# A change to a kernel

A Trainium2 kernel in raw Bass. Each change is traced through the code before it is run; then its result is given, and at the end why.

## The inputs

From the reference program:

~~~python
D_MODEL = 1024
BATCH = 1
SEQ = 512
DEPTH = 2
MIX_WIDTH = D_MODEL
MLA_WIDTH = D_MODEL // 2
SGU_WIDTH = D_MODEL // 4
POOL_WIDTH = D_MODEL // 4
MLA_HEADS = 4
V_HEAD = MLA_WIDTH // MLA_HEADS
QK_NOPE = 64
QK_ROPE = 32
QK_HEAD = QK_NOPE + QK_ROPE
Q_LORA = D_MODEL // 4
KV_LORA = D_MODEL // 8
ROPE_THETA = 10000.0
Q_BLOCK = 128
SGU_HEADS = 4
SGU_HEAD_DIM = SGU_WIDTH // SGU_HEADS
CHUNK = 128
POOL_WINDOWS = (2, 4, 8, 16)
POOL_GROUPS = len(POOL_WINDOWS)
POOL_GROUP_DIM = POOL_WIDTH // POOL_GROUPS
IN_WIDTH = Q_LORA + KV_LORA + QK_ROPE + 2 * SGU_WIDTH + POOL_WIDTH
FFN_HIDDEN = -(-8 * D_MODEL // (3 * 256)) * 256
EPS = 1e-6
HG_HEADS = 4
HG_HEAD_DIM = 128
HG_DIM = HG_HEADS * HG_HEAD_DIM
GLA_HEADS = 4
GLA_DK = 64
GLA_DV = 128
GLA_KDIM = GLA_HEADS * GLA_DK
GLA_VDIM = GLA_HEADS * GLA_DV
GLA_RANK = 16
GLA_TAU = 16.0
LA_CHUNK = 64
NSA_HEADS = 8
NSA_KV_GROUPS = 2
NSA_REP = NSA_HEADS // NSA_KV_GROUPS
NSA_DH = 64
NSA_DIM = NSA_HEADS * NSA_DH
SLC_BLK = 64
def setup_inputs(seed=0):
    out = dict(first_inputs(seed))
    for name, value in second_inputs(seed + 1).items():
        if name != "x":
            out[name + "_2"] = value
    return out
def setup_inputs(seed=0):
    import zlib
    import numpy as np
    out = dict(_drawn_inputs(seed))
    spreads = {}
    factors = {'g_mix_norm': 3.57,
     'g_q_lat': 8.0,
     'g_kv_lat': 4.229,
     'g_q_head': 7.56,
     'g_k_head': 8.0,
     'g_sgu_v': 26.944,
     'b_spatial': 8.0,
     'g_out_mla': 6.026,
     'g_out_sgu': 8.0,
     'g_out_pool': 8.0,
     'g_ffn_norm': 6.457,
     'norm1_g_2': 4.216,
     'hg_lb_2': 8.0,
     'hg_norm_g_2': 44.994,
     'gla_b_2': 4.319,
     'gla_norm_g_2': 43.733,
     'cmp_pos_k_2': 157.688,
     'cmp_pos_v_2': 123.098,
     'cmp_w1_k_2': 10.016,
     'cmp_w2_k_2': 9.751,
     'norm2_g_2': 19.251,
     'final_norm_g_2': 25.788,
     'cmp_w1_v_2': 2.724}
    for name, (base, spread) in spreads.items():
        noise = np.random.default_rng([zlib.crc32(name.encode()), seed]).standard_normal(out[name].shape)
        drawn = base * np.exp(spread * noise) if base else spread * noise
        out[name] = __import__('jax').numpy.asarray(drawn.astype(out[name].dtype))
    for name, factor in factors.items():
        out[name] = (out[name] * factor).astype(out[name].dtype)
    return out
~~~

## The kernel

This version passes the check below. Parts that the changes do not touch are left out, as marked.

~~~python
import math
from contextlib import ExitStack
import numpy as np
# ... lines 4 to 9 stand in the diff
ALU = mybir.AluOpType
AX_X = mybir.AxisListType.X
P = 128
T = 512
NT = T // P
D = 1024
ND = D // P
LAYERS = 2
EPS = 1e-6
NEG = -1e30
TILE = 1024
RING = 3
FB = 22
MIX1_TILES = 21
MIX2_TILES = 87
FFN_TILES = 3 * FB
PER1 = MIX1_TILES + FFN_TILES
PER2 = MIX2_TILES + FFN_TILES
BASE2 = LAYERS * PER1
ALL_TILES = LAYERS * (PER1 + PER2)
NCMP = T // 16 - 1
LEVELS = [1, 2, 4, 8, 16, 32, 64]
HEADS1, QK1, NOPE1 = 4, 96, 64
def columns(spec):
    out, at = {}, 0
    for name, n in spec:
        out[name] = slice(at, at + n)
        at += n
    return out, at
CONST, NCONST = columns([
    ("ident", P), ("ones", P), ("negdiag", P), ("rot2", P), ("rot1", QK1), ("causalT", P),
    ("levels", 8 * P), ("cos2", T), ("sin2", T), ("negcmp", NT * NCMP), ("invcount", 32), ("invwin", 2),
    ("invfreq", 1), ("eps", 1), ("eps96", 1), ("validcmp", NT), ("lb", 8), ("gfinal", ND)])
PAR1, NPAR1 = columns([
    ("g_in", ND), ("g_q", 2), ("g_kv", 1), ("g_qh", 1), ("g_kh", 1), ("pool_scale", 2), ("g_out", ND),
    ("g_ffn", ND), ("g_sgu", 256), ("w_sp", 4 * P), ("b_sp", 2 * T), ("w_pool", 256)])
PAR2, NPAR2 = columns([
    ("g_in", ND), ("g_hg", 4), ("gla_b", 2), ("g_gla", 4), ("g_ffn", ND), ("w_gla", 256),
    ("pos_k", 16), ("pos_v", 16), ("w2_k", P), ("w2_v", 64)])
NPAR = max(NPAR1, NPAR2)
class Signal:
    def __init__(self, sem, per, start=0):
        self.sem, self.per, self.start = sem, per, start
    def __call__(self, n, k):
        return self.sem, n * self.per + (self.start + k)
def build(nc, xT, pos, wstream, params, const, outT):
    ctx = ExitStack()
    with ctx:
        def sb(name, shape, dt=F32):
            return ctx.enter_context(nc.sbuf_tensor(name, shape, dt))
# ... lines 60 to 74 stand in the diff
        def view(off, *dims):
            n = int(np.prod(dims))
            assert off + n <= ARENA, (off, dims)
            a = arena[:, off:off + n]
            if len(dims) == 1:
                return a
# ... lines 81 to 88 stand in the diff
        ST = [view(W0 + 2048 * i, 4, T) for i in range(2)]
        PS0 = [0, P, 3 * P, 6 * P]
        PT0 = [0, 4 * P, 7 * P, 9 * P]
        sq = view(W0 + 5120, 2, T)
        m1, m1_at = {}, {}
        at = 0
        for name, dims in [("qlat", (2, T)), ("kvlat", (T,)), ("krope", (T,)), ("u", (2, T)), ("v", (NT, 256)),
                           ("pin", (2, T + 16)), ("win_a", (T + 16,)), ("win_b", (T + 16,)), ("qh", (4, T)),
                           ("kh", (4, T)), ("V", (NT, T)), ("mix", (ND, T)), ("sqlat", (3, T)),
                           ("cos", (T,)), ("sin", (T,)), ("ta", (T,)), ("tb", (T,)), ("sqkr", (T,)), ("win_m", (2, T))]:
            m1[name] = view(at, *dims)
            m1_at[name] = at
            at += int(np.prod(dims))
        assert at <= W0, at
        m2 = {}
        at = 0
        for name, dims in [("hq", (4, T)), ("hk", (4, T)), ("hlf", (4, T)), ("hv", (NT, T)), ("hy", (4, T)),
                           ("gq", (2, T)), ("gk", (2, T)), ("glf", (2, T)), ("gv", (NT, T)), ("gy", (4, T)),
                           ("nq", (4, T)), ("ck", (2, T)), ("cv", (2, T)), ("ks", (2, T)), ("kw", (2, T)),
                           ("nv", (NT, 256)), ("gate", (NT, 24)), ("hid", (124,)), ("kc", (62,)), ("vc", (128,)),
                           ]:
            m2[name] = view(at, *dims)
            at += int(np.prod(dims))
        assert at <= W0, at
        at = W0 + 6144
# ... lines 114 to 129 stand in the diff
        s_pos = ctx.enter_context(nc.semaphore("positions_loaded"))
        s_par = signal("params_loaded", 16)
        s_init = ctx.enter_context(nc.semaphore("vector_setup"))
        s_rope = ctx.enter_context(nc.semaphore("rope_angles"))
# ... lines 134 to 137 left out
        n_ss = signal("norm_sum", 1)
        n_ln = signal("norm_log", 1)
        n_rs = signal("norm_rstd", 1)
        h_ready = signal("h_block_ready", ND, 1)
# ... lines 142 to 148 stand in the diff
        lat_ss = signal("latent_sum", 2)
        lat_ln = signal("latent_log", 2)
        lat_rs = signal("latent_rstd", 2)
        lat_n = signal("latent_normed", 3)
# ... lines 153 to 179 left out
        wo_mm = signal("w_out_product", ND)
# ... lines 181 to 202 left out
        ln_x0 = signal("lin_suffix_zeroed", 6)
# ... lines 204 to 247 left out
        block = ctx.enter_context(nc.Block())
# ... lines 249 to 273 left out
        order = [("hf", 4, 0), ("glr", 1, 4), ("ngate", 1, 4), ("hq", 4, 5), ("hog", 4, 9), ("gog", 4, 13),
                 ("hi", 4, 17), ("gdec", 2, None), ("gk", 2, 21), ("gq", 2, 23), ("gv", 4, 25), ("nq", 4, 29),
# ... lines 276 to 285 left out
        def tile_in(l, base, per, t):
            return slot[t % RING], l * (16 * per // RING) + 16 * ((base + t) // RING + 1)
        FREE1 = [(z_mm, k) for k in (1, 2, 3, 4, 5, 6, 7, 8, 9, 10, 14, 22)] + \
                [(wo_mm, j + 1) for j in range(ND)] + ["pad"]
# ... lines 290 to 294 left out
        FREE2 += [(wo_mm, j + 1) for j in range(ND)]
        assert len(FREE1) == MIX1_TILES and len(FREE2) == MIX2_TILES, (len(FREE1), len(FREE2))
        @block.sync
        def _(sp):
            def load(t, r):
                sp.dma_start(ring[:, r, :],
                             wstream[bass.ds(t, 1)].rearrange("a p n -> p (a n)")).then_inc(slot[r], 16)
            def layer(l, nf, base, per, free):
                mix = len(free)
                sp.wait_ge(*h_ready(2 * nf, 0))
# ... lines 305 to 335 stand in the diff
            with sp.Fori(0, LAYERS) as l:
                layer(l, l, 0, PER1, FREE1)
            with sp.Fori(0, LAYERS) as l:
                layer(l, l + LAYERS, BASE2, PER2, FREE2)
            sp.wait_ge(*h_ready(8, ND))
            sp.dma_start(outT, h[:, :, :].rearrange("p a t -> p (a t)")).then_inc(s_out, 16)
            sp.wait_ge(s_out, 16)
        @block.tensor
        def _(pe):
            def product(out, lhsT, rhs, start=True, stop=True):
                return pe.matmul(out, lhsT, rhs, start=start, stop=stop)
            def norm(n):
                for j in range(ND):
                    pe.wait_ge(*n_sq(n, j + 1))
                    last = product(bank[0][:, :], C("ones"), h[:, j, :], j == 0, j == ND - 1)
                last.then_inc(n_ss.sem, 1)
            def wide(out, r, rhs, n=ND, cols=P):
                for k in range(n):
                    last = product(out, ring[:, r, k * P:k * P + cols], rhs[:, k, :], k == 0, k == n - 1)
                return last
            def token_major(out, r, first=0, cols=P):
                for m in range(NT):
                    for k in range(ND):
# ... lines 359 to 395 stand in the diff
            def scores(s, l, u, q, k):
                for t in range(NT):
                    if u > 0:
                        pe.wait_ge(*s["exped"](l, NT * (u - 1) + t + 1))
                    b = bank[3 + t]
                    product(b[:, 0:(t + 1) * P], q[:, t * P:t * P + P], k[:, 0:(t + 1) * P], True, False)
                    product(b[:, t * P:(t + 1) * P], C("ident"), C("negdiag"), False, True)\
                        .then_inc(s["scores"].sem, 1)
            def turn_and_pv(s, l, u, v, out, bank_free, first, more):
                pe.wait_ge(*s["scaled"](l, NT * (u + 1)))
                for st in range(NT):
# ... lines 407 to 410 left out
                    for t in range(st, NT):
                        off = PS0[t] + st * P
                        last = pe.transpose(b[:, (t - st) * P:(t - st + 1) * P],
                                            prob[:, u % 2, off:off + P], C("ident"))
# ... lines 415 to 417 left out
                for st in range(NT):
                    pe.wait_ge(*s["turned_out"](l, NT * u + st + 1))
                    last = product(out[:, st * P:T], v(st), probT[:, u % 2, PT0[st]:PT0[st] + (NT - st) * P],
                                   first and st == 0, (not more) and st == NT - 1)
                return last
            def mixer1(l):
                def z_wait(g, tile=None):
                    if tile is not None:
                        pe.wait_ge(*tile_in(l, 0, PER1, tile))
# ... lines 427 to 435 left out
                pe.wait_ge(*h_ready(2 * l, ND))
                for g in range(4):
                    z_wait(g, g)
                    wide(bank[g % 3][:, :], g % RING, h).then_inc(z_mm.sem, 1)
                for c in range(2):
                    z_wait(4 + c, 4 + c)
                    token_major(bank[(4 + c) % 3], (4 + c) % RING).then_inc(z_mm.sem, 1)
                    lat_sum(c)
                for g in range(6, 10):
                    z_wait(g, g)
                    wide(bank[g % 3][:, :], g % RING, h).then_inc(z_mm.sem, 1)
                def head(i):
# ... lines 448 to 450 left out
                    if i < 4:
                        pe.wait_ge(*lat_n(l, 2))
                        for c in range(2):
                            at = c * 384 + i * QK1
                            last = product(b[0:QK1, :], ring[:, 10 % RING, at:at + QK1], m1["qlat"][:, c, :],
                                           c == 0, c == 1)
                    else:
                        pe.wait_ge(*lat_n(l, 3))
                        at = (i - 4) * NOPE1
# ... lines 460 to 475 left out
                def rotate(i):
# ... lines 477 to 480 left out
                    product(bank[5 + i % 2][0:QK1, :], C("rot1", slice(0, QK1)), hv).then_inc(hd_rot.sem, 1)
# ... lines 482 to 489 left out
                for m in range(NT):
                    z_wait(18 + m)
                    product(bank[(18 + m) % 3][:, :], m1["kvlat"][:, m * P:m * P + P],
                            ring[:, 11 % RING, 256:768]).then_inc(z_mm.sem, 1)
# ... lines 494 to 506 left out
                for b in range(2):
                    pe.wait_ge(*pl_m(l, b + 1))
                    product(bank[5 + b][:, :], par[:, PAR1["w_pool"]][:, b * P:b * P + P],
                            m1["win_m"][:, b, :]).then_inc(pl_mm.sem, 1)
# ... lines 511 to 535 left out
            def mixer2(l):
                def project(key):
# ... lines 538 to 545 left out
                    elif name == "glr":
                        pe.wait_ge(*tile_in(l, BASE2, PER2, tile))
# ... lines 548 to 550 left out
                    elif name in ("hi", "gv", "nv"):
                        pe.wait_ge(*tile_in(l, BASE2, PER2, tile + i))
                        last = token_major(b, (tile + i) % RING)
                    else:
                        pe.wait_ge(*tile_in(l, BASE2, PER2, tile + i))
                        last = wide(b[:, :], (tile + i) % RING, h)
                    last.then_inc(y_mm.sem, 1)
                pe.wait_ge(*h_ready(4 + 2 * l, ND))
# ... lines 559 to 605 left out
                for i in range(7):
                    if i >= 2:
                        pe.wait_ge(*rp_u(l, i - 1))
                    product(bank[i % 2][:, :], C("rot2"), raw_block(i)).then_inc(rp_mm.sem, 1)
                pe.wait_ge(*ln_st(l, 80))
                for kv, (data, done, posn, b1, b2) in enumerate(((m2["ck"], rp_o(l, 8), "pos_k", 4, 5),
                                                                 (m2["cv"], cv_o(l, 3), "pos_v", 6, 3))):
                    pe.wait_ge(*done)
                    for half in range(2):
                        t = 39 + 2 * kv + half
                        pe.wait_ge(*tile_in(l, BASE2, PER2, t))
# ... lines 617 to 624 left out
                product(bank[0][:, 0:62], par[:, PAR2["w2_k"]], m2["hid"][:, 0:62]).then_inc(cc_mm.sem, 1)
# ... lines 626 to 654 left out
                for u in range(17):
# ... lines 656 to 660 left out
                    if u >= 1:
# ... lines 662 to 664 left out
                        at = 128 * win + 64 * (hd // 4)
# ... lines 666 to 672 left out
                with pe.Fori(0, 4) as it:
                    for r in range(6):
# ... lines 675 to 677 left out
                        sem, v = tile_in(l, BASE2, PER2, 43 + r)
                        pe.wait_ge(sem, v + it * 48)
                        pe.wait_ge(mg_s.sem, l * 24 + it * 6 + (mg_s.start + r - 2))
                        wide(bank[r % 3][:, :], (43 + r) % RING, h).then_inc(mg_mm.sem, 1)
                    for r in range(6):
                        sem, v = tile_in(l, BASE2, PER2, 49 + r // 2)
# ... lines 684 to 686 left out
                        for c in range(4):
                            at = (r % 2) * 512 + c * P
                            last = product(bank[3 + r % 3][:, :], ring[:, (49 + r // 2) % RING, at:at + P],
# ... lines 690 to 692 left out
                w_out(l + LAYERS, m2["m"], l, BASE2, PER2, 79)
            def lin_pv(l, head):
# ... lines 695 to 697 left out
                else:
                    pe.wait_ge(*y_out(l, Y["hi", 3][0] + 1))
                if head >= 4:
                    pe.wait_ge(*y_out(l, Y["gv", 3][0] + 1))
                for st in range(NT):
                    last = product(bank[7][:, st * P:T], lin_value(head, st), ST[head % 2][:, st, st * P:T],
                                   st == 0, st == NT - 1)
                last.then_inc(ln_pv.sem, 1)
            def lin_sum(l, head):
# ... lines 707 to 724 stand in the diff
                return C(name, rows)
            def rsqrt(out_i, psum, rows, scale, eps_name, ln_sig, ln_at, rs_sig, rs_free):
                sc.activation(lnv[rows, out_i, :], psum[rows, :], ACT.Ln, bias=eps(rows, eps_name), scale=scale)\
                    .then_inc(ln_sig.sem, 1)
# ... lines 729 to 731 left out
                sc.activation(rstd[rows, out_i, :], lnv[rows, out_i, :], ACT.Exp, scale=-0.5)\
                    .then_inc(rs_sig.sem, 1)
            ALL = slice(0, P)
            def norm(n):
                for j in range(ND):
                    sc.wait_ge(*x_ready(n, j + 1))
                    sc.activation(h[:, j, :], x[:, j, :], ACT.Square).then_inc(n_sq.sem, 1)
# ... lines 739 to 744 stand in the diff
                    sc.activation(sil[:, r, :], bank[r][:, :], ACT.Silu).then_inc(silu.sem, 1)
                with sc.Fori(0, 7) as it:
                    for r in range(3):
                        gate(r, r, it)
                gate(FB - 1, 0, 0)
# ... lines 750 to 758 left out
            def turned_copies(s, l, u):
                if u >= 2:
                    sc.wait_ge(*s["pv"](l, u - 1))
                for st in range(NT):
                    c = NT * u + st
                    sc.wait_ge(*s["turned"](l, c + 1))
                    sc.activation(probT[:, u % 2, PT0[st]:PT0[st] + (NT - st) * P],
                                  bank[(7, 2)[c % 2]][:, 0:(NT - st) * P], ACT.Copy).then_inc(s["turned_out"].sem, 1)
            def mixer1(l):
# ... lines 768 to 770 left out
                for g in range(3):
# ... lines 772 to 774 left out
                    sc.activation(dst, bank[g][:, :], ACT.Copy).then_inc(z_out.sem, 1)
                sc.wait_ge(*z_mm(l, 4))
                sc.activation(m1["sqkr"][64:96, :], bank[0][64:96, :], ACT.Square).then_inc(hd_sq.sem, 1)
                sc.activation(m1["krope"][64:96, :], bank[0][64:96, :], ACT.Copy).then_inc(z_out.sem, 1)
# ... lines 779 to 784 left out
                for g in range(6, 10):
                    sc.wait_ge(*z_mm(l, g + 1))
                    dst = m1["u"][:, g - 6, :] if g < 8 else m1["pin"][:, g - 8, 16:16 + T]
                    sc.activation(dst, bank[g % 3][:, :], ACT.Copy).then_inc(z_out.sem, 1)
# ... lines 789 to 809 left out
                for m in range(NT):
                    sc.wait_ge(*z_mm(l, 19 + m))
                    sc.activation(m1["V"][:, m, :], bank[(18 + m) % 3][:, :], ACT.Copy).then_inc(z_out.sem, 1)
                for b in range(2):
                    sc.wait_ge(*sg_g(l, b + 1))
                    sc.activation(h[:, 4 + b, :], m1["mix"][:, 4 + b, :], ACT.Square).then_inc(mx_sq.sem, 1)
# ... lines 816 to 827 left out
                for u in range(HEADS1 + 1):
                    if u < HEADS1:
                        exps(at1, l, u)
                    if u >= 1:
# ... lines 832 to 835 left out
                        sc.activation(m1["mix"][:, w, :], bank[w % 2][:, :], ACT.Copy).then_inc(o1_out.sem, 1)
                mix_rstd(2)
            def mixer2(l):
# ... lines 839 to 880 left out
                def out_copy(hd):
# ... lines 882 to 886 left out
                    sc.activation(m2["ob"][:, hd % 2, :], bank[7][:, :], ACT.Copy).then_inc(lo_o.sem, 1)
# ... lines 888 to 921 left out
                for kv, (b1, b2) in enumerate(((4, 5), (6, 3))):
                    sc.wait_ge(*ch_mm(l, 2 * kv + 2))
                    sc.activation(small[:, 40 + kv:41 + kv], bank[b2][:, 0:1], ACT.Copy).then_inc(ch_b.sem, 1)
# ... lines 925 to 928 left out
                sc.activation(m2["kc"], bank[0][:, 0:62], ACT.Copy).then_inc(cc_o.sem, 1)
                sc.wait_ge(*cc_mm(l, 2))
                sc.activation(m2["vc"][0:NCMP, :], bank[1][0:NCMP, 0:P], ACT.Copy).then_inc(cc_o.sem, 1)
                for hd in range(9):
                    if hd < 8:
                        sc.wait_ge(*cs_d(l, hd + 1))
                        sc.activation(cm[:, hd % 2, :], cm[:, hd % 2, :], ACT.Exp).then_inc(cs_e.sem, 1)
# ... lines 936 to 954 left out
            sc.wait_ge(s_const, 16)
            sc.sem_inc(silu.sem, silu.start)
            sc.sem_inc(mg_s.sem, mg_s.start)
            R1 = slice(64, 96)
            sc.wait_ge(s_rope, 9)
            sc.activation(m1["cos"][R1, :], m1["sin"][R1, :], ACT.Sin, scale=0.5).then_inc(s_ropea, 1)
            sc.wait_ge(s_ropea, 1)
            sc.activation(m1["sin"][R1, :], m1["sin"][R1, :], ACT.Sin).then_inc(s_ropea, 1)
            sc.wait_ge(lb_s, 3)
            sc.activation(lbt[:, 0:8], lbt[:, 0:8], ACT.Exp).then_inc(lb_e, 1)
            with sc.Fori(0, LAYERS) as l:
                norm(2 * l)
                mixer1(l)
                norm(2 * l + 1)
                ffn(l)
            with sc.Fori(0, LAYERS) as l:
                norm(2 * l + 4)
                mixer2(l)
                norm(2 * l + 5)
                ffn(l + LAYERS)
            norm(8)
        @block.vector
        def _(ve):
            def mul(out, a, b):
                return ve.tensor_tensor(out, a, b, ALU.mult)
            def add(out, a, b):
                return ve.tensor_tensor(out, a, b, ALU.add)
            def norm(n, nf, gains):
                ve.wait_ge(*n_rs(n, 1))
                if nf is not None:
                    ve.wait_ge(*s_par(nf, 16))
# ... lines 986 to 998 stand in the diff
                hidden(FB - 1, 0, 0)
                ve.wait_ge(*down_mm(nf, FB))
                for j in range(ND):
                    add(x[:, j, :], x[:, j, :], bank[j][:, :]).then_inc(x_ready.sem, 1)
            def w_out(nf):
                for j in range(ND):
                    ve.wait_ge(*wo_mm(nf, j + 1))
# ... lines 1006 to 1012 left out
            def scale(s, l, u, gates):
# ... lines 1014 to 1018 left out
                if gates is not None:
                    mul(inv, inv, gates).then_inc(s["gated"].sem, 1)
                    ve.wait_ge(*s["gated"](l, u + 1))
                for t in range(NT):
                    v = prob[:, u % 2, PS0[t]:PS0[t] + (t + 1) * P]
                    ve.tensor_scalar(v, v, small[:, 32 + c + t:33 + c + t], None, ALU.mult)\
                        .then_inc(s["scaled"].sem, 1)
            def mixer1(l):
                def gain(name, j, rows=slice(0, P)):
# ... lines 1028 to 1041 left out
                mul(sgt, m1["v"], m1["v"]).then_inc(sg_q.sem, 1)
                ve.wait_ge(*sg_q(l, 1))
                ve.tensor_reduce(small[:, 0:4], sgt, AX_X, ALU.add).then_inc(sg_ss.sem, 1)
                for hd in range(4):
                    w = par[:, PAR1["w_sp"]][:, hd * P:hd * P + P]
                    mul(w, w, C("causalT")).then_inc(sg_w.sem, 1)
# ... lines 1048 to 1058 left out
                def head_rope(i):
# ... lines 1060 to 1064 left out
                    mul(m1["tb"][r1, :], bank[5 + i % 2][r1, :], m1["sin"][r1, :]).then_inc(hd_t.sem, 1)
                    mul(v, v, m1["cos"][r1, :]).then_inc(hd_t.sem, 1)
                    ve.wait_ge(*hd_t(l, 2 * i + 2))
                    add(v, v, m1["tb"][r1, :]).then_inc(hd_r.sem, 1)
# ... lines 1069 to 1074 left out
                for m in range(NT):
                    ve.scalar_tensor_tensor(m1["v"][:, m, :], m1["v"][:, m, :], small[:, 8 + m:9 + m],
                                            par[:, PAR1["g_sgu"]], ALU.mult, ALU.mult).then_inc(sg_v.sem, 1)
# ... lines 1078 to 1084 left out
                low, high = slice(0, 64), slice(64, P)
# ... lines 1086 to 1099 left out
                    step(ve.scalar_tensor_tensor(m1["win_m"][:, b, :], B[:, 16:W], C("invwin")[:, b:b + 1],
                                                 p_[:, 16:W], ALU.mult, ALU.subtract))
                    step(mul(A[:, 0:16], B[:, 16:32], C("invcount")[:, 16 * b:16 * b + 16]))
                    ve.tensor_tensor(m1["win_m"][:, b, 0:16], A[:, 0:16], p_[:, 16:32], ALU.subtract)\
                        .then_inc(pl_m.sem, 1)
                assert steps[0] == pw.per, steps[0]
                for b in range(2):
                    ve.wait_ge(*sg_mm(l, b + 1))
                    v = m1["mix"][:, 4 + b, :]
                    add(v, bank[3 + b][:, :], par[:, PAR1["b_sp"]][:, b * T:b * T + T]).then_inc(sg_z.sem, 1)
                    ve.wait_ge(*sg_z(l, b + 1))
                    mul(v, v, m1["u"][:, b, :]).then_inc(sg_g.sem, 1)
# ... lines 1112 to 1128 left out
            def mixer2(l):
# ... lines 1130 to 1133 left out
                for i in range(4):
# ... lines 1135 to 1137 left out
                    ve.tensor_scalar(kk, kk, om, None, ALU.mult).then_inc(hf_k.sem, 1)
                    ve.tensor_scalar(f, f, om, lb, ALU.mult, ALU.add).then_inc(hf_m.sem, 1)
                    ve.wait_ge(*hf_m(l, i + 1))
                    ve.tensor_scalar(f, f, 1e-19, None, ALU.max).then_inc(hf_f.sem, 1)
                for i in range(2):
# ... lines 1143 to 1147 left out
                    ve.tensor_scalar(f, f, 1 / 16, None, ALU.mult).then_inc(gl_f.sem, 1)
                def place(v, group0, heads):
                    for n, (hd, _, _) in enumerate(heads):
# ... lines 1151 to 1158 left out
                        if v < 8:
                            mask = C("levels")[:, v * P:v * P + P].unsqueeze(1).broadcast_to([P, NT, P])
                            src = b[:, :].rearrange("p (a b) -> p a b", a=NT)
                            if v == 0:
                                last = mul(diag4(hd % 2), src, mask)
# ... lines 1164 to 1166 left out
                        elif v == 8:
# ... lines 1168 to 1173 left out
                def lin_out(hd):
# ... lines 1175 to 1177 left out
                    g = par[:, PAR2["g_hg" if hd < 4 else "g_gla"]][:, hd % 4:hd % 4 + 1]
                    ve.scalar_tensor_tensor(o, o, g, rstd[:, hd % 2, :], ALU.mult, ALU.mult).then_inc(lo_n.sem, 1)
                    ve.wait_ge(*lo_n(l, hd + 1))
                    y = lin_gate(hd)
                    mul(y, y, o).then_inc(lo_y.sem, 1)
                group0 = 0
                for u, q, k, lf, heads in LIN:
                    X = m2["X"]
                    if u >= 4:
                        for hd, _, _ in LIN[u - 1][4]:
                            lin_out(hd)
                    ve.memset(X, 0.0).then_inc(ln_x0.sem, 1)
                    for v in range(1, 10):
                        m = 1 << (v - 1)
                        qo, ko = qsl[:, v % 2, :], ksl[:, v % 2, :]
                        ve.wait_ge(*ln_e(l, 9 * u + v))
                        if v == 1 and u >= 4:
                            ve.wait_ge(*y_out(l, Y["gq", u - 4][0] + 1))
                        elif v == 1:
                            ve.wait_ge(*y_out(l, Y["hq", u][0] + 1))
                        mul(halves(qo, m, 1), halves(q, m, 1), compact(m2["Eq"], m)).then_inc(ln_q.sem, 1)
                        if v >= 2:
                            ve.wait_ge(*ln_f(l, 8 * u + v - 1))
                            mul(halves(ko, m, 0), halves(k, m, 0), compact(m2["Ek"], m)).then_inc(ln_k.sem, 1)
                        if v <= 8:
                            if v == 1:
                                ve.wait_ge(*ln_x0(l, u + 1))
                            else:
                                ve.wait_ge(*ln_p(l, 8 * u + v - 1))
                            add(halves(X, m, 0), halves(X, m, 0), ends(lf, m, 1)).then_inc(ln_x.sem, 1)
                            ve.wait_ge(*ln_x(l, 8 * u + v))
                            add(halves(lf, m, 1), halves(lf, m, 1), ends(lf, m, 0)).then_inc(ln_p.sem, 1)
                        place(v - 1, group0, heads)
                        if 0 < u < 4 and v == 6:
                            lin_out(u - 1)
                    place(9, group0, heads)
                    group0 += 10 * len(heads)
                for hd, _, _ in LIN[-1][4]:
                    lin_out(hd)
                for i in range(7):
# ... lines 1218 to 1220 left out
                    mul(ropes, bank[i % 2][:, :], C("sin2")).then_inc(rp_u.sem, 1)
                    mul(ropec, raw_block(i), C("cos2")).then_inc(rp_t.sem, 1)
# ... lines 1223 to 1227 left out
                    dst = (m2["ck"], m2["ks"], m2["kw"])[i - 4]
                    for g in range(2):
                        src = slice(64 * g, 64 * g + 64)
# ... lines 1231 to 1240 left out
                for hd in range(8):
# ... lines 1242 to 1245 left out
                    add(cm[:, hd % 2, :], bank[2 + hd % 2][:, 0:NT * NCMP], C("negcmp")).then_inc(cs_m.sem, 1)
# ... lines 1247 to 1249 left out
                    ve.tensor_tensor(c, c, per_tile(small[:, 44:48]), ALU.subtract).then_inc(cs_d.sem, 1)
# ... lines 1251 to 1255 left out
                    mul(small[:, 52:56], small[:, 52:56], C("validcmp")).then_inc(cs_v.sem, 1)
                    ve.wait_ge(*cs_v(l, hd + 1))
                    mul(small[:, 52:56], small[:, 52:56], m2["gate"][:, :, 3 * hd]).then_inc(cs_g.sem, 1)
                    ve.wait_ge(*cs_g(l, hd + 1))
                    mul(c, c, per_tile(small[:, 52:56])).then_inc(cs_p.sem, 1)
# ... lines 1261 to 1266 left out
                with ve.Fori(0, 4) as it:
                    for r in range(6):
# ... lines 1269 to 1271 left out
                        m = m2["m"][:, bass.ds(it * 2 + j, 1), :].rearrange("p a t -> p (a t)")
                        out = (m, ropec, ropes)[b]
                        mul(out, m2["sig"][:, r, :], bank[3 + r % 3][:, :]).then_inc(br_m.sem, 1)
# ... lines 1275 to 1281 left out
                w_out(l + LAYERS)
            ve.sem_inc(act_ready.sem, act_ready.start)
            ve.sem_inc(br_m.sem, br_m.start)
            ve.sem_inc(h_ready.sem, h_ready.start)
            ve.wait_ge(s_x0, 16)
            for j in range(ND):
                ve.tensor_copy(x[:, j, :], arena[:, j * T:(j + 1) * T]).then_inc(x_ready.sem, 1)
            ve.memset(qsl[:, :, :], 0.0).then_inc(s_init, 1)
            ve.memset(ksl[:, :, :], 0.0).then_inc(s_init, 1)
            ve.wait_ge(s_init, 2)
            R1 = slice(64, 96)
            ang, turns, pf = m1["sin"][R1, :], m1["cos"][R1, :], m1["tb"][R1, :]
            ve.wait_ge(s_const, 16)
            ve.wait_ge(s_pos, 16)
            k = [0]
            def step(i):
                k[0] += 1
                i.then_inc(s_rope, 1)
                ve.wait_ge(s_rope, k[0])
            step(ve.tensor_copy(pf, m1["ta"][R1, :].bitcast(I32)))
            step(ve.tensor_scalar(ang, pf, C("invfreq", R1), None, ALU.mult))
            step(ve.tensor_scalar(turns, ang, 1 / (2 * math.pi), 12582912.0, ALU.mult, ALU.add))
            step(ve.tensor_scalar(turns, turns, 12582912.0, None, ALU.subtract))
            for part in TWO_PI_PARTS:
                step(ve.scalar_tensor_tensor(ang, turns, -part, ang, ALU.mult, ALU.add))
            step(ve.tensor_scalar(ang, ang, 3.1415925, -3.1415925, ALU.min, ALU.max))
            a, b = C("lb")[:, 0:4], C("lb")[:, 4:8]
            ve.tensor_tensor(lbt[:, 8:12], a, b, ALU.max).then_inc(lb_s, 1)
            ve.wait_ge(lb_s, 1)
            ve.tensor_tensor(lbt[:, 0:4], a, lbt[:, 8:12], ALU.subtract).then_inc(lb_s, 1)
            ve.tensor_tensor(lbt[:, 4:8], b, lbt[:, 8:12], ALU.subtract).then_inc(lb_s, 1)
# ... lines 1313 to 1318 left out
            lb_step(add(lbt[:, 8:12], lbt[:, 0:4], lbt[:, 4:8]))
            lb_step(ve.reciprocal(lbt[:, 12:16], lbt[:, 8:12]))
            lb_step(mul(lbt[:, 0:4], lbt[:, 0:4], lbt[:, 12:16]))
            lb_step(mul(lbt[:, 4:8], lbt[:, 4:8], lbt[:, 12:16]))
            lb_step(add(lbt[:, 8:12], lbt[:, 0:4], lbt[:, 4:8]))
            lb_step(ve.tensor_tensor(lbt[:, 16:20], lbt[:, 0:4], lbt[:, 0:4], ALU.subtract))
            lb_step(ve.tensor_tensor(lbt[:, 20:24], lbt[:, 8:12], lbt[:, 0:4], ALU.subtract))
            lb_step(ve.tensor_scalar(lbt[:, 24:32], lbt[:, 16:24], -1.0, 1.0, ALU.mult, ALU.add))
            ve.wait_ge(s_ropea, 2)
            step(mul(turns, turns, turns))
            step(ve.tensor_scalar(turns, turns, -2.0, 1.0, ALU.mult, ALU.add))
# ... lines 1330 to 1341 stand in the diff
    out, rest = [], 2 * math.pi
    for _ in range(4):
        e = math.floor(math.log2(rest))
        q = 2.0 ** (e - 7)
# ... lines 1346 to 1349 left out
def constants(hg_lb, final_norm_g):
# ... lines 1351 to 1353 left out
    c[:, CONST["ones"]] = 1
# ... lines 1355 to 1357 left out
    for m in range(P):
        if m % 64 < 8:
            rot[m + 8, m] = -1
        elif m % 64 < 16:
# ... lines 1362 to 1375 left out
    cos, sin = np.ones((P, T)), np.zeros((P, T))
# ... lines 1377 to 1419 left out
def stream2(w_in, w1_k, w1_v, branches, w_out, gate, up, down):
    sizes = dict(hq=512, hf=512, hi=512, hog=512, gq=256, gk=256, gv=512, glr=16, gog=512, nq=512, nkc=128,
                 nvc=128, nks=128, nvs=128, nkw=128, nvw=128, ngate=24, mgate=3072)
    s, at = {}, 0
# ... lines 1424 to 1493 left out
~~~

## The check

Each version is built for the chip and then run in the instruction-level simulator with its race detector on. The run must end, and the outputs must be finite and agree with the reference within bounds. A version can fail by a data race, a semaphore race, a deadlock, NaN or inf, wrong values, a read of memory that it has not written, or a refusal by the build. The simulator fills memory that was never written with NaN and refuses most reads of bytes that still belong to an earlier tile.

## Change 1, to the kernel above

~~~diff
--- before.py
+++ after.py
@@ -4,6 +4,7 @@
 import concourse.bass as bass
 from concourse import mybir
 F32 = mybir.dt.float32
+F32R = mybir.dt.float32r
 I32 = mybir.dt.int32
 U32 = mybir.dt.uint32
 ACT = mybir.ActivationFunctionType
@@ -60,15 +61,26 @@
         def signal(name, per, start=0):
             return Signal(ctx.enter_context(nc.semaphore(name)), per, start)
         x = sb("x", [P, ND, T])
-        h = sb("h", [P, ND, T])
         ring = sb("ring", [P, RING, TILE])
         cst = sb("cst", [P, NCONST])
         par = sb("par", [P, NPAR])
         lnv = sb("lnv", [P, 2, T])
         rstd = sb("rstd", [P, 2, T])
         small = sb("small", [P, 64])
+        cm = sb("cm", [P, 2, NT * NCMP])
+        lbt = sb("lbt", [P, 40])
+        rope2 = sb("rope2", [P, 2, T])
         ARENA = 33200
-        arena = sb("arena", [P, ARENA])
+        with nc.sbuf_tensor("h", [P, ND, T], F32) as h, nc.sbuf_tensor("arena", [P, ARENA], F32) as arena:
+            pass
+        h_hi = sb("h_hi", [P, ND, T], F32R)
+        act_hi = sb("act_hi", [P, FB, T], F32R)
+        act_lo = sb("act_lo", [P, FB, T], F32R)
+        sil = sb("sil", [P, 3, T])
+        h_lo = sb("h_lo", [P, ND, T], F32R)
+        sb("arena_gap", [P, ARENA - (2 * FB + 3 + ND) * T - 4 * TILE])
+        w_hi = sb("w_hi", [P, 2, TILE], F32R)
+        w_lo = sb("w_lo", [P, 2, TILE], F32R)
         bank = [ctx.enter_context(nc.psum_tensor(f"bank{i}", [P, T], F32)) for i in range(8)]
         def C(name, rows=slice(0, P)):
             return cst[rows, CONST[name]]
@@ -81,8 +93,6 @@
             if len(dims) == 2:
                 return a.rearrange("p (a b) -> p a b", a=dims[0])
             return a.rearrange("p (a b c) -> p a b c", a=dims[0], b=dims[1])
-        act = view(0, FB, T)
-        sil = view(FB * T, 3, T)
         W0 = 25000
         prob = view(W0, 2, 1280)
         probT = view(W0 + 2560, 2, 1280)
@@ -114,16 +124,13 @@
         for name, dims in [("X", (T,)), ("Eq", (256,)), ("Ek", (256,)), ("ob", (2, T))]:
             m2[name] = view(at, *dims)
             at += int(np.prod(dims))
-        rope2 = sb("rope2", [P, 2, T])
         ropec, ropes = rope2[:, 0, :], rope2[:, 1, :]
         ksl = rope2
         qsl = view(W0 + 4096, 2, T)
-        cm = sb("cm", [P, 2, NT * NCMP])
         m2["cmpT"] = view(0, 8, T)
         m2["m"] = view(0, ND, T)
         m2["sig"] = view(4096, 6, T)
         sgt = view(m1_at["ta"], NT, 256)
-        lbt = sb("lbt", [P, 40])
         slot = [ctx.enter_context(nc.semaphore(f"weights_in_slot{r}")) for r in range(RING)]
         s_const = ctx.enter_context(nc.semaphore("constants_loaded"))
         s_x0 = ctx.enter_context(nc.semaphore("x_loaded"))
@@ -142,7 +149,13 @@
         gu_mm = signal("gate_up_product", 2 * FB)
         silu = signal("gate_silu", FB, 3)
         act_ready = signal("ffn_hidden_ready", FB, 3)
-        down_mm = signal("down_tile_done", FB, RING)
+        down_mm = signal("down_tile_done", FB)
+        act_v = signal("ffn_hidden_value", FB)
+        act_h = signal("ffn_hidden_high", FB)
+        h_v = signal("ffn_input_value", ND)
+        h_h = signal("ffn_input_high", ND)
+        w_h = signal("weight_tile_high", FFN_TILES)
+        w_split = signal("weight_tile_split", FFN_TILES, RING)
         z_mm = signal("z1_product", 22)
         z_out = signal("z1_copied", 22)
         z_sq = signal("z1_squares", 3)
@@ -305,31 +318,22 @@
                 sp.dma_start(par[:, :], params[bass.ds(nf, 1)].rearrange("a p n -> p (a n)")).then_inc(s_par.sem, 16)
                 def wait_product(t):
                     if t < 0:
-                        sp.wait_ge(*down_mm(nf, t + 1))
+                        sp.wait_ge(*w_split(nf, t + 1))
                     elif t < mix:
                         if free[t] == "pad":
                             sp.wait_ge(*tile_in(l, base, per, t))
                         else:
                             sem, k = free[t]
                             sp.wait_ge(*sem(nf if sem is wo_mm else l, k))
-                    elif t < mix + 2 * FB:
-                        sp.wait_ge(*gu_mm(nf, t - mix + 1))
                     else:
-                        sp.wait_ge(*down_mm(nf, t - mix - 2 * FB + 1))
+                        sp.wait_ge(*w_split(nf, t - mix + 1))
                 for t in range(mix + 2 * RING):
                     wait_product(t - RING)
                     load(l * per + (base + t), t % RING)
-                with sp.Fori(1, 7) as it:
+                with sp.Fori(1, 11) as it:
                     for r in range(6):
-                        sp.wait_ge(gu_mm.sem, nf * gu_mm.per + it * 6 + (r - RING + 1))
+                        sp.wait_ge(w_split.sem, nf * FFN_TILES + it * 6 + (w_split.start + r - RING + 1))
                         load(l * per + it * 6 + (base + mix + r), r % RING)
-                for t in range(mix + 42, mix + 48):
-                    wait_product(t - RING)
-                    load(l * per + (base + t), t % RING)
-                with sp.Fori(0, 6) as it:
-                    for r in range(RING):
-                        sp.wait_ge(down_mm.sem, nf * down_mm.per + it * RING + (down_mm.start + 2 + r))
-                        load(l * per + it * RING + (base + mix + 48 + r), r)
             sp.dma_start(cst[:, :], const).then_inc(s_const, 16)
             sp.dma_start(arena[:, 0:ND * T], xT).then_inc(s_x0, 16)
             sp.dma_start(m1["ta"].bitcast(I32), pos).then_inc(s_pos, 16)
@@ -359,37 +363,44 @@
                         last = product(out[:, m * cols:(m + 1) * cols], h[:, k, m * P:m * P + P],
                                        ring[:, r, k * P + first:k * P + first + cols], k == 0, k == ND - 1)
                 return last
+            def halves_product(out, w, k, hi, lo, start, stop):
+                ks = slice(k * P, k * P + P)
+                product(out, w_hi[:, w, ks], hi, start, False)
+                product(out, w_hi[:, w, ks], lo, False, False)
+                return product(out, w_lo[:, w, ks], hi, False, stop)
             def w_out(nf, rhs, l, base, per, tile):
                 for j in range(ND):
                     pe.wait_ge(*tile_in(l, base, per, tile + j))
                     wide(bank[j][:, :], (tile + j) % RING, rhs).then_inc(wo_mm.sem, 1)
-            def ffn(nf, norm_pass, l, base, per, mix):
+            def ffn(nf, norm_pass):
                 def gate_up(g, r, it):
                     for w, (banks, used) in enumerate(((bank[0:3], silu), (bank[3:6], act_ready))):
-                        t = 2 * r + w
-                        sem, v = tile_in(l, base, per, mix + 2 * g + w)
-                        pe.wait_ge(sem, v + it * 32)
+                        pe.wait_ge(w_split.sem, nf * FFN_TILES + it * 6 + (w_split.start + 2 * g + w + 1))
                         pe.wait_ge(used.sem, nf * FB + it * RING + (used.start + g - 2))
-                        wide(banks[r][:, :], t % RING, h).then_inc(gu_mm.sem, 1)
+                        for k in range(ND):
+                            if r == 0 and w == 0:
+                                pe.wait_ge(*h_ready(norm_pass, k + 1))
+                            last = halves_product(banks[r][:, :], w, k, h_hi[:, k, :], h_lo[:, k, :],
+                                                  k == 0, k == ND - 1)
+                        last.then_inc(gu_mm.sem, 1)
                 with pe.Fori(0, 7) as it:
                     for r in range(3):
-                        if r == 0:
-                            pe.wait_ge(*h_ready(norm_pass, ND))
                         gate_up(r, r, it)
                 gate_up(FB - 1, 0, 0)
                 def down(d, it, first=False, last=False):
-                    sem, v = tile_in(l, base, per, mix + 2 * FB + d)
-                    pe.wait_ge(sem, v + it * 16)
-                    r = (mix + 2 * FB + d) % RING
-                    hid = act[:, d, :] if isinstance(it, int) else \
-                        act[:, bass.ds(it * 3 + d, 1), :].rearrange("p a t -> p (a t)")
+                    pe.wait_ge(w_split.sem, nf * FFN_TILES + it * 6 + (w_split.start + 2 * FB + d + 1))
+                    if isinstance(it, int):
+                        hi, lo = act_hi[:, d, :], act_lo[:, d, :]
+                    else:
+                        hi, lo = (a[:, bass.ds(it * 6 + d, 1), :].rearrange("p a t -> p (a t)")
+                                  for a in (act_hi, act_lo))
                     for j in range(ND):
-                        i = product(bank[j][:, :], ring[:, r, j * P:j * P + P], hid, first, last)
+                        i = halves_product(bank[j][:, :], d % 2, j, hi, lo, first, last)
                     i.then_inc(down_mm.sem, 1)
                 pe.wait_ge(*act_ready(nf, FB))
                 down(0, 0, first=True)
-                with pe.Fori(0, 6) as it:
-                    for d in range(1, 4):
+                with pe.Fori(0, 3) as it:
+                    for d in range(1, 7):
                         down(d, it)
                 for d in range(19, FB):
                     down(d, 0, last=d == FB - 1)
@@ -707,18 +718,51 @@
                 pe.wait_ge(*lo_o(l, head + 1))
                 product(bank[7][:, :], C("ones"), sq[:, head % 2, :]).then_inc(lo_ss.sem, 1)
             pe.wait_ge(s_const, 16)
-            pe.sem_inc(down_mm.sem, down_mm.start)
             with pe.Fori(0, LAYERS) as l:
                 norm(2 * l)
                 mixer1(l)
                 norm(2 * l + 1)
-                ffn(l, 2 * l + 1, l, 0, PER1, MIX1_TILES)
+                ffn(l, 2 * l + 1)
             with pe.Fori(0, LAYERS) as l:
                 norm(2 * l + 4)
                 mixer2(l)
                 norm(2 * l + 5)
-                ffn(l + LAYERS, 2 * l + 5, l, BASE2, PER2, MIX2_TILES)
+                ffn(l + LAYERS, 2 * l + 5)
             norm(8)
+        @block.gpsimd
+        def _(po):
+            def layer(l, nf, base, mix, per):
+                def split(s, it=0):
+                    raw, w = ring[:, (mix + s) % RING, :], s % 2
+                    sem, v = tile_in(l, base, per, mix + s)
+                    po.wait_ge(sem, v + it * 32)
+                    if s < 2:
+                        po.wait_ge(*wo_mm(nf, 1))
+                    elif s < 2 * FB + 2:
+                        po.wait_ge(gu_mm.sem, nf * gu_mm.per + it * 6 + (s - 1))
+                    else:
+                        po.wait_ge(down_mm.sem, nf * down_mm.per + it * 6 + (s - 2 * FB - 1))
+                    po.tensor_tensor(w_hi[:, w, :], raw, raw, ALU.max).then_inc(w_h.sem, 1)
+                    po.wait_ge(w_h.sem, nf * FFN_TILES + it * 6 + (s + 1))
+                    po.tensor_tensor(w_lo[:, w, :], raw, w_hi[:, w, :].bitcast(F32), ALU.subtract)\
+                        .then_inc(w_split.sem, 1)
+                for s in range(2):
+                    split(s)
+                with po.Fori(0, 7) as it:
+                    for s in range(2, 8):
+                        split(s, it)
+                for s in range(44, 46):
+                    split(s)
+                with po.Fori(0, 3) as it:
+                    for s in range(46, 52):
+                        split(s, it)
+                for s in range(64, 66):
+                    split(s)
+            po.sem_inc(w_split.sem, w_split.start)
+            with po.Fori(0, LAYERS) as l:
+                layer(l, l, 0, MIX1_TILES, PER1)
+            with po.Fori(0, LAYERS) as l:
+                layer(l, l + LAYERS, BASE2, MIX2_TILES, PER2)
         @block.scalar
         def _(sc):
             def eps(rows, name="eps"):
@@ -739,6 +783,9 @@
                 sc.wait_ge(*n_ss(n, 1))
                 rsqrt(0, bank[0], ALL, 1.0 / D, "eps", n_ln, (n, 1), n_rs, None)
             def ffn(nf):
+                for j in range(ND):
+                    sc.wait_ge(*h_v(nf, j + 1))
+                    sc.activation(h_hi[:, j, :], sil[:, j % 3, :], ACT.Copy).then_inc(h_h.sem, 1)
                 def gate(g, r, it):
                     sc.wait_ge(gu_mm.sem, nf * gu_mm.per + it * 6 + (2 * g + 1))
                     sc.wait_ge(act_ready.sem, nf * FB + it * RING + (act_ready.start + g - 2))
@@ -986,13 +1033,34 @@
                 for j in range(ND):
                     ve.scalar_tensor_tensor(h[:, j, :], x[:, j, :], gains[:, j:j + 1], rstd[:, 0, :],
                                             ALU.mult, ALU.mult).then_inc(h_ready.sem, 1)
+            def ffn_norm(n, nf, gains):
+                ve.wait_ge(*n_rs(n, 1))
+                def low(j):
+                    ve.wait_ge(*h_h(nf, j + 1))
+                    ve.tensor_tensor(h_lo[:, j, :], sil[:, j % 3, :], h_hi[:, j, :].bitcast(F32),
+                                     ALU.subtract).then_inc(h_ready.sem, 1)
+                for j in range(ND):
+                    if j >= 3:
+                        ve.wait_ge(*h_ready(n, j - 2))
+                    ve.scalar_tensor_tensor(sil[:, j % 3, :], x[:, j, :], gains[:, j:j + 1], rstd[:, 0, :],
+                                            ALU.mult, ALU.mult).then_inc(h_v.sem, 1)
+                    if j >= 1:
+                        low(j - 1)
+                low(ND - 1)
             def ffn(nf):
                 def hidden(g, r, it):
                     ve.wait_ge(silu.sem, nf * FB + it * RING + (silu.start + g + 1))
                     ve.wait_ge(gu_mm.sem, nf * gu_mm.per + it * 6 + (2 * g + 2))
-                    out = act[:, g, :] if isinstance(it, int) else \
-                        act[:, bass.ds(it * 3 + g, 1), :].rearrange("p a t -> p (a t)")
-                    mul(out, sil[:, r, :], bank[3 + r][:, :]).then_inc(act_ready.sem, 1)
+                    if isinstance(it, int):
+                        hi, lo = act_hi[:, g, :], act_lo[:, g, :]
+                    else:
+                        hi, lo = (a[:, bass.ds(it * 3 + g, 1), :].rearrange("p a t -> p (a t)")
+                                  for a in (act_hi, act_lo))
+                    mul(sil[:, r, :], sil[:, r, :], bank[3 + r][:, :]).then_inc(act_v.sem, 1)
+                    ve.wait_ge(act_v.sem, nf * FB + it * 3 + (g + 1))
+                    ve.tensor_scalar(hi, sil[:, r, :], 1.0, None, ALU.mult).then_inc(act_h.sem, 1)
+                    ve.wait_ge(act_h.sem, nf * FB + it * 3 + (g + 1))
+                    ve.tensor_tensor(lo, sil[:, r, :], hi.bitcast(F32), ALU.subtract).then_inc(act_ready.sem, 1)
                 with ve.Fori(0, 7) as it:
                     for r in range(3):
                         hidden(r, r, it)
@@ -1330,12 +1398,12 @@
             with ve.Fori(0, LAYERS) as l:
                 norm(2 * l, l, par[:, PAR1["g_in"]])
                 mixer1(l)
-                norm(2 * l + 1, None, par[:, PAR1["g_ffn"]])
+                ffn_norm(2 * l + 1, l, par[:, PAR1["g_ffn"]])
                 ffn(l)
             with ve.Fori(0, LAYERS) as l:
                 norm(2 * l + 4, l + LAYERS, par[:, PAR2["g_in"]])
                 mixer2(l)
-                norm(2 * l + 5, None, par[:, PAR2["g_ffn"]])
+                ffn_norm(2 * l + 5, l + LAYERS, par[:, PAR2["g_ffn"]])
                 ffn(l + LAYERS)
             norm(8, None, C("gfinal"))
 def parts_of_two_pi():
~~~

### Trace

1. Hunks in order.
 - Import: adds `F32R`.
 - Allocation: `h` and `arena` are opened and closed at once; `h_hi`, `act_hi`, `act_lo`, `sil`, `h_lo`, a gap, `w_hi` and `w_lo` are laid in the freed bytes. `cm`, `lbt` and `rope2` move ahead of them.
 - Views: the old `act = view(0, FB, T)` and `sil = view(FB * T, 3, T)` go.
 - Semaphores: `down_mm` loses its start; `act_v`, `act_h`, `h_v`, `h_h`, `w_h`, `w_split` (start 3) are added.
 - SP: FFN loads wait for `w_split`, in one loop of 6.
 - PE: three products per block from the hi/lo halves; `ffn` waits on `w_split`, not the DMA.
 - GpSimd: a new block splits each ring tile into `w_hi`/`w_lo`.
 - ACT: `ffn` first copies `sil` to `h_hi`.
 - DVE: `ffn_norm` is new; `hidden` writes hi and lo.

2. Layout, in fp32 elements per partition. `h` is 8*512 = 4096, and so is `h_hi`. With allocation in order, the arena bytes then hold `act_hi` 0..11264, `act_lo` 11264..22528, `sil` 22528..24064, `h_lo` 24064..28160, a gap of 33200 - 28160 - 4096 = 944 to 29104, `w_hi` 29104..31152, `w_lo` 31152..33200. The sum is exactly `ARENA`, so space does not grow. The aliasing is deliberate, so every older arena resident must be dead during the FFN or be rewritten before its next read.

3. Ring and SP. The first loop loads FFN tiles 0..5. `Fori(1, 11)` loads 6..65, which makes 66. At it=1, r=0, tile 6 waits `nf*66 + 6 + (3 + 0 - 3 + 1)` = nf*66+7, so 4 real splits: tile 3, the former tenant of that slot, is split. At it=10, r=5, tile 65 waits nf*66+66, so 63 splits: tile 62 is done. At a layer's start, t=-3 waits nf*66+1; for nf=0 the initial 3 meets it, and for nf=1 it means 64 splits of layer 0 less the start of 3... corrected: nf=1 gives 67, so 64 real splits, meaning tile 63, which sat three tiles before the next layer. It closes.

4. GpSimd splits. `it * 32` per six tiles is two loads of 16 per slot. Tiles are 0,1; 2..43; 44,45; 46..63; 64,65. Tile 2 overwrites buffer 0 after `gu_mm` >= 1, product 0. Tile 44 waits 43, product 42. Tile 46 waits `down_mm` >= 1, the down product on tile 44. Tile 65 waits 20, the product on tile 63. The hi write is followed by a wait on `w_h` before lo reads it, which the Trainium skill demands for Pool only across cores but is satisfied here anyway. Operands are SBUF only, so the ban on PSUM for GpSimd is kept.

5. PE reads. Gate/up tile 2g+w uses buffer w, equal to its parity. Down d waits `w_start + 2*FB + d + 1`; `Fori(0, 3)` with d=1..6 covers 1..18, then 19..21. Tile 44+d has parity d%2. Bank reuse waits (`silu`, `act_ready`, start 3) are unchanged: g=3 waits for the consumer of g=0. Each output has one start and one stop over 24 products, or 66 for down. Banks 0..7 for down start after `act_ready(nf, FB)`. It closes.

6. FFN input. DVE writes `sil[j % 3]`, raises `h_v`; ACT waits, writes `h_hi`, raises `h_h`; DVE waits, writes `h_lo`, raises `h_ready`. At j=3, `h_ready(n, 1)` says low(0) ended, itself after the ACT read of slot 0. `h_ready` still gains 8 per norm. Does ACT overwrite `h` squares still being read by PE? No: ACT passed `n_ss` before `rsqrt`, and DVE `n_rs` before `h_v`. The first `Silu` into `sil[0]` follows `gu_mm`, whose product waited for all eight `h_ready`. Closed.

7. Hidden. DVE multiplies in place in `sil`, waits `act_v`, writes hi, waits `act_h`, writes lo, raises `act_ready`. At g=3 the ACT wait is nf*22+3+1, so hidden 0 has ended. At g=21 it is nf*22+3+19. Closed.

8. Does `w_hi`/`w_lo` (29104..33200) meet a live mixer buffer? `probT` is 27560..30120, `sq` 30120..31144, `qsl` 29096..30120, and X, Eq, Ek, ob run 31144..33192. Tiles 0 and 1 wait for `wo_mm(nf, 1)`, whose rhs spans all the mixer output blocks; PE products complete in program order by the Trainium skill's TensorE page, so earlier `probT` and `sq` reads are over. `qsl` is zeroed only at setup, but `probT` already overlapped it in mixer 1, and the masks `C("levels")` discard stale halves. X has its own `memset`. Some producers are left out, but the printed lines show nothing unordered.

9. Is any resident of 11264..22528 expected to survive an FFN? The old FFN ended at 22*512 + 3*512 = 12800. The new `act_lo` reaches 22528. The m1 list sums as: qlat 0, kvlat 1024, krope 1536, u 2048, v 3072, pin 4096, win_a 5152, win_b 5680, qh 6208, kh 8256, V 10304, mix 12352, sqlat 16448, cos 17984, sin 18496, ta 19008. So cos and sin occupy 17984..19008, above the old 12800 but inside `act_lo`, from offset 6720, in blocks 13 to 15.

10. Are cos and sin rebuilt per layer? They are computed once before the loops: `step(ve.tensor_copy(pf, m1["ta"][R1, :].bitcast(I32)))`, the ACT `Sin` lines after `s_rope`, then `mul(turns, turns, turns)`. The semaphores `s_rope` and `s_pos` are plain, not per layer, and `pos` is loaded once. In mixer 1 `head_rope` only reads: `mul(m1["tb"][r1, :], bank[5 + i % 2][r1, :], m1["sin"][r1, :])` and `mul(v, v, m1["cos"][r1, :])`.

11. Follow it. Layer 0 mixer 1 reads good tables. In layer 0's FFN, `ve.tensor_tensor(lo, sil[:, r, :], hi.bitcast(F32), ALU.subtract)` for g=13, 14 and 15 writes all 128 partitions, rows 64..96 included. In layer 1, `head_rope` multiplies by rounding remainders, near zero or zero, in place of cosines and sines. The 32 rotary rows of the queries and keys largely vanish, so the attention logits lose position and a third of their width.

12. Would this surface first as a race or NaN? The overwriting and the later read are both on DVE with many semaphore waits between, and setup's ACT writes are ordered through `s_ropea`. The values are written and finite. With `g_q_head` and `g_k_head` multiplied by about 8, the logits matter, so the layer 1 attention output moves well past rounding. Mixer 2 uses `cos2`/`sin2` from `cst`, which is untouched.

13. Weighing. The semaphore counts and the new engine block trace clean. The certain fault on every schedule is that the enlarged hidden buffer covers the once-built rotary tables, so the second pass of mixer 1 gives wrong finite values. A build objection to the fp32r operands or the closed tensors is the lesser possibility; nothing printed supports it. The forecast is a mismatch with the reference.

Verdict before the run: it gives wrong values (chance of passing: 6 in 100).

### Result

The version was refused by the build.

~~~text
AssertionError: tensor_tensor on nc.gpsimd: max with in0 dt.float32, in1 dt.float32 and out dt.float32r has no Pool-engine datapath: with a floating-point out the Pool engine runs only pow, or add, subtract and mult on floating-point inputs (neuron-cc: NCC_IBIR766 "the Pool engine only supports pow/add/subtract/mult for float TensorTensor", or NCC_IXCG966 / NCC_IXCG083 when in0 is a 32- or 64-bit integer); use nc.vector.tensor_tensor
  line 732, in build: @block.gpsimd
  line 763, in _: layer(l, l, 0, MIX1_TILES, PER1)
  line 750, in layer: split(s)
  line 745, in split: po.tensor_tensor(w_hi[:, w, :], raw, raw, ALU.max).then_inc(w_h.sem, 1)
~~~

## Trying a fix

The message refuses `po.tensor_tensor(w_hi[:, w, :], raw, raw, ALU.max)`: with a floating-point output, the Pool engine's TensorTensor runs only pow, add, subtract and mult. The change uses max of `raw` with itself to round a tile to fp32r. The repair can keep that rounding on GpSimd with a permitted operation; multiplying by 1.0 does so, as `hidden` does on the Vector engine. The following subtract is permitted. Steps 9 to 11 already name a second fault, which the build stop hides: `act_lo` covers the once-built tables at 17984 to 19008. The tables need 1024 columns outside the FFN buffers. `rope2` has exactly two rows of 512, and its printed users, `ksl`, `ropec` and `ropes`, belong to mixer 2. Setup zeroes it before the tables are written.

~~~diff
--- before.py
+++ after.py
@@ -126,4 +126,5 @@
             at += int(np.prod(dims))
         ropec, ropes = rope2[:, 0, :], rope2[:, 1, :]
+        m1["cos"], m1["sin"] = ropec, ropes
         ksl = rope2
         qsl = view(W0 + 4096, 2, T)
@@ -743,5 +744,5 @@
                     else:
                         po.wait_ge(down_mm.sem, nf * down_mm.per + it * 6 + (s - 2 * FB - 1))
-                    po.tensor_tensor(w_hi[:, w, :], raw, raw, ALU.max).then_inc(w_h.sem, 1)
+                    po.tensor_scalar(w_hi[:, w, :], raw, 1.0, None, ALU.mult).then_inc(w_h.sem, 1)
                     po.wait_ge(w_h.sem, nf * FFN_TILES + it * 6 + (s + 1))
                     po.tensor_tensor(w_lo[:, w, :], raw, w_hi[:, w, :].bitcast(F32), ALU.subtract)\
~~~

The multiplication keeps each value and rounds it on output, with every semaphore count unchanged. The tables now lie outside all FFN buffers, and no allocation grows. Mixer 2 starts with finite table values in the unused halves of `ksl`, where its second pass already meets stale values. The risks are a Pool refusal of the scalar form, a left-out mixer 1 use of `rope2`, and a fault in the aliased tensors. A pass is more likely than not. Chance of passing: 72 in 100.

The patched version read memory that it had not written, or went out of bounds.

~~~text
RuntimeError: Attempt to read data for sbuf tensor arena (id: 17) accessed memory that's potentially conflicting with
  - w_hi (line 60, 
~~~

### A second try, on top of the first

The first fault is gone: the build passed and the simulator ran, so a fault that the refusal hid now shows. The message, cut after `w_hi (line 60,`, says that a read through `arena` met bytes claimed by `w_hi`. `qsl` starts at W0 + 4096 = 29096 and ends at 30120, while `w_hi` holds 29104 to 31152. `qsl` is zeroed only at setup; for each level `mul(halves(qo, m, 1), ...)` writes one set of halves, and the masked products likely read the whole block. Formerly the stale halves were finite `arena` bytes; now the FFN leaves them to `w_hi`. Step 8 wrongly trusted the masks. The repair can rewrite all of `qsl` after the FFN that precedes each mixer 2 pass, before the first level. `ksl` lies in `rope2`, outside the overlap, and `X` has its own memset.

~~~diff
--- before.py
+++ after.py
@@ -1256,4 +1256,7 @@
                         for hd, _, _ in LIN[u - 1][4]:
                             lin_out(hd)
+                    if u == 0:
+                        ve.memset(qsl[:, :, :], 0.0).then_inc(s_init, 1)
+                        ve.wait_ge(s_init, l + 3)
                     ve.memset(X, 0.0).then_inc(ln_x0.sem, 1)
                     for v in range(1, 10):
~~~

Each mixer 2 pass now writes both `qsl` buffers through `arena` before any level reads them. The FFN's last product, already awaited by the Vector engine, orders the memset after all uses of `w_hi`. Setup raises `s_init` to 2, so the passes reach 3 and 4, matching `l + 3`. The cut message may concern a left-out read, such as one of `sq`, and another partly written buffer may follow; still, `qsl` is the clearest candidate. Chance of passing: 70 in 100.

The patched version passed the check.

The `qsl` memset and its wait were the only new hunk, so the run bears out that the refused read was of `qsl`; the products that read it are left out. The memset satisfies the simulator's rule about who owns the bytes, and by the printed lines it changes no result: the unmodified kernel passed with leftovers of `probT` in those halves, and the weight values that the FFN leaves there are finite as well. For this read the patch only quiets the check. It was not run on a chip. The `rope2` hunk was never run alone, so the table overwrite is not proven. Each pass of mixer 2 gains one memset and one wait ahead of the first level. The setup memset of `qsl` looks redundant now; dropping it would also need the wait for 2 on `s_init` and the wait for `l + 3` to be lowered by one each.

## Why change 1 failed

The operation rule comes from the message: a floating-point output limits the Pool engine's `tensor_tensor` to a short list of operations, whatever memory the operands lie in. Before the change no printed GpSimd code ran arithmetic; the FFN weights went from `ring` straight to the products.

The runs showed a second fault, of ownership. The simulator refuses most reads through one tensor of bytes that a later tensor over the same memory wrote last. Before the change every tenant of that memory was a view of the one `arena` tensor, so a leftover could be read there, and a mask could discard it. With the FFN buffers as separate tensors, a mask applied after the product comes too late, because the read itself is refused. Where an FFN buffer has written the bytes, whatever a pass reads through `arena` has to be written through `arena` since the last FFN, or has to live elsewhere.

On a chip. The build refuses this version, so no program exists and nothing reaches a chip.

The trace in hindsight. Step 4 went wrong. Its legality test for the new Pool instructions was "Operands are SBUF only, so the ban on PSUM for GpSimd is kept"; the operation with its dtypes was never tested. The line with `ALU.max` and the `F32R` declaration were both printed. Step 13 repeated the omission by saying that nothing printed supported a build objection to the fp32r operands.

Step 8 computed the overlap of `qsl` with the new weight tiles and then let it pass, on the ground that "the masks `C("levels")` discard stale halves". Step 2 had already set the right test: a resident has to be dead during the FFN or be rewritten before its next read. The run after the first try refused a read through `arena` of bytes of `w_hi`, and the pass after the memset shows that `qsl` had failed that test.

Steps 9 to 11 recount correctly that `cos` and `sin` lie inside `act_lo` and are built once. No run showed that overwrite, since the first try moved the tables together with the cure for the refusal. Step 12 expected wrong finite values from it; by the ownership rule the read of the tables through `arena` would be refused first (not run). The patched version keeps the tables in `rope2`, outside the reused memory.

To carry over. When a change moves elementwise work to GpSimd, check each operation together with its operand dtypes against what the Pool engine runs, not only the memory its operands lie in. With a floating-point output and floating-point inputs, `tensor_tensor` there takes pow, add, subtract and mult, and not max. When a change lays new tensors over an old one, list every part of the old tensor under the new ones that is set once and read later, partly written buffers included; each needs a rewrite before its next read, or a place outside the overlap. A mask applied afterwards can make the leftover values harmless, but the simulator still refuses most such reads.
